# Attention softmax scaling folded into the masked row reduction, and the queues of the final output stores

A Trainium2 kernel in Tile, reviewed for correctness before it was run.

## The reference

~~~python
import jax, jax.numpy as jnp
from jax import lax
import numpy as np
D_MODEL = 2048
BATCH = 1
SEQ = 256
DEPTH = 2
PLE_DIM = 256
POOL_EXPAND = 2
E_POOL = POOL_EXPAND * D_MODEL
POOL_WINDOWS = (2, 4, 8, 16)
N_POOL_GROUPS = len(POOL_WINDOWS)
G_POOL = E_POOL // N_POOL_GROUPS
N_HEADS = D_MODEL // 128
Q_RANK = 512
KV_RANK = 512
NOPE_DIM = 128
ROPE_DIM = 64
V_DIM = 128
QK_DIM = NOPE_DIM + ROPE_DIM
E_MLA = N_HEADS * V_DIM
ROPE_THETA = 10000.0
Q_BLOCK = 128
SM_SCALE = QK_DIM ** -0.5
NEG_INF = -1e30
EPS = 1e-6
N_POOL_LAYERS = (DEPTH + 1) // 2
N_MLA_LAYERS = DEPTH // 2
MLA_IN_DIM = Q_RANK + KV_RANK + ROPE_DIM + E_MLA
kernel_name = "hybrid_pool_mla_sandwich_ple"
def rms_norm(x, g):
    xf = x.astype(jnp.float32)
    y = xf * lax.rsqrt(jnp.mean(xf * xf, axis=-1, keepdims=True) + EPS)
    return (y * g.astype(jnp.float32)).astype(x.dtype)
def rope(x, cos, sin):
    x1, x2 = jnp.split(x.astype(jnp.float32), 2, axis=-1)
    out = jnp.concatenate([x1 * cos - x2 * sin, x2 * cos + x1 * sin], axis=-1)
    return out.astype(x.dtype)
def pool_mixer(xn, w_in, w_group, scale, w_out):
    B, S, _ = xn.shape
    z = xn @ w_in
    u, g = jnp.split(z, 2, axis=-1)
    uf = u.astype(jnp.float32)
    csum = jnp.concatenate([jnp.zeros((B, 1, E_POOL), jnp.float32), jnp.cumsum(uf, axis=1)], axis=1)
    t = jnp.arange(S)
    pooled = []
    for j, w in enumerate(POOL_WINDOWS):
        sl = slice(j * G_POOL, (j + 1) * G_POOL)
        c = csum[:, :, sl]
        lagged = jnp.concatenate([jnp.zeros((B, w - 1, G_POOL), jnp.float32), c[:, :S - w + 1]], axis=1)
        count = jnp.minimum(t + 1, w).astype(jnp.float32)[None, :, None]
        pooled.append((c[:, 1:] - lagged) / count - uf[:, :, sl])
    pooled = jnp.stack(pooled, axis=2).astype(xn.dtype)
    mixed = jnp.einsum('bsgc,gcd->bsgd', pooled, w_group).reshape(B, S, E_POOL)
    return (mixed * scale * jax.nn.silu(g)) @ w_out
def causal_block_attention(q, k, v):
    B, S, H, Dq = q.shape
    nb = S // Q_BLOCK
    qb = q.reshape(B, nb, Q_BLOCK, H, Dq).transpose(1, 0, 2, 3, 4)
    kpos = jnp.arange(S)
    def one_block(args):
        qi, blk = args
        qpos = blk * Q_BLOCK + jnp.arange(Q_BLOCK)
        s = jnp.einsum('bqhd,bkhd->bhqk', qi, k, preferred_element_type=jnp.float32) * SM_SCALE
        s = jnp.where(kpos[None, :] <= qpos[:, None], s, NEG_INF)
        pr = jax.nn.softmax(s, axis=-1).astype(v.dtype)
        return jnp.einsum('bhqk,bkhd->bqhd', pr, v)
    out = lax.map(one_block, (qb, jnp.arange(nb)))
    return out.transpose(1, 0, 2, 3, 4).reshape(B, S, H, V_DIM)
def mla_mixer(xn, cos, sin, w_in, q_norm, w_uq, kv_norm, w_ukv, w_out):
    B, S, _ = xn.shape
    z = xn @ w_in
    q_lat = z[..., :Q_RANK]
    kv_lat = z[..., Q_RANK:Q_RANK + KV_RANK]
    k_pe = z[..., Q_RANK + KV_RANK:Q_RANK + KV_RANK + ROPE_DIM]
    g = z[..., Q_RANK + KV_RANK + ROPE_DIM:]
    q = (rms_norm(q_lat, q_norm) @ w_uq).reshape(B, S, N_HEADS, QK_DIM)
    kv = (rms_norm(kv_lat, kv_norm) @ w_ukv).reshape(B, S, N_HEADS, NOPE_DIM + V_DIM)
    q_nope, q_pe = q[..., :NOPE_DIM], q[..., NOPE_DIM:]
    k_nope, v = kv[..., :NOPE_DIM], kv[..., NOPE_DIM:]
    q_pe = rope(q_pe, cos[:, :, None, :], sin[:, :, None, :])
    k_pe = rope(k_pe, cos, sin)
    q = jnp.concatenate([q_nope, q_pe], axis=-1)
    k = jnp.concatenate([k_nope, jnp.broadcast_to(k_pe[:, :, None, :], (B, S, N_HEADS, ROPE_DIM))], axis=-1)
    o = causal_block_attention(q, k, v).reshape(B, S, E_MLA)
    return (o * jax.nn.silu(g)) @ w_out
def setup_inputs(seed: int = 0) -> dict:
    key = jax.random.key(seed)
    ks = jax.random.split(key, 24)
    f32 = jnp.float32
    def nrm(k, shape, fan_in):
        return jax.random.normal(k, shape, f32) * (fan_in ** -0.5)
    def gain(k, shape):
        return 1.0 + 0.02 * jax.random.normal(k, shape, f32)
    offs = jax.random.randint(ks[2], (BATCH, 1), 0, 1024, dtype=jnp.int32)
    positions = offs + jnp.arange(SEQ, dtype=jnp.int32)[None, :]
    return {
        "x": jax.random.normal(ks[0], (BATCH, SEQ, D_MODEL), f32),
        "p": jax.random.normal(ks[1], (DEPTH, BATCH, SEQ, PLE_DIM), f32),
        "positions": positions,
        "pre_norm": gain(ks[3], (DEPTH, D_MODEL)),
        "post_norm": gain(ks[4], (DEPTH, D_MODEL)),
        "pool_w_in": nrm(ks[5], (N_POOL_LAYERS, D_MODEL, 2 * E_POOL), D_MODEL),
        "pool_w_group": nrm(ks[6], (N_POOL_LAYERS, N_POOL_GROUPS, G_POOL, G_POOL), G_POOL),
        "pool_scale": gain(ks[7], (N_POOL_LAYERS, E_POOL)),
        "pool_w_out": nrm(ks[8], (N_POOL_LAYERS, E_POOL, D_MODEL), E_POOL),
        "mla_w_in": nrm(ks[9], (N_MLA_LAYERS, D_MODEL, MLA_IN_DIM), D_MODEL),
        "mla_q_norm": gain(ks[10], (N_MLA_LAYERS, Q_RANK)),
        "mla_w_uq": nrm(ks[11], (N_MLA_LAYERS, Q_RANK, N_HEADS * QK_DIM), Q_RANK),
        "mla_kv_norm": gain(ks[12], (N_MLA_LAYERS, KV_RANK)),
        "mla_w_ukv": nrm(ks[13], (N_MLA_LAYERS, KV_RANK, N_HEADS * (NOPE_DIM + V_DIM)), KV_RANK),
        "mla_w_out": nrm(ks[14], (N_MLA_LAYERS, E_MLA, D_MODEL), E_MLA),
        "ple_norm": gain(ks[15], (DEPTH, D_MODEL)),
        "ple_w_gate": nrm(ks[16], (DEPTH, D_MODEL, D_MODEL), D_MODEL),
        "ple_w_proj": nrm(ks[17], (DEPTH, PLE_DIM, D_MODEL), PLE_DIM),
    }
def reference(x, p, positions, pre_norm, post_norm, pool_w_in, pool_w_group, pool_scale, pool_w_out,
              mla_w_in, mla_q_norm, mla_w_uq, mla_kv_norm, mla_w_ukv, mla_w_out,
              ple_norm, ple_w_gate, ple_w_proj):
    inv_freq = ROPE_THETA ** (-jnp.arange(0, ROPE_DIM, 2, dtype=jnp.float32) / ROPE_DIM)
    ang = positions.astype(jnp.float32)[..., None] * inv_freq
    cos, sin = jnp.cos(ang), jnp.sin(ang)
    h = x
    for i in range(DEPTH):
        xn = rms_norm(h, pre_norm[i])
        j = i // 2
        if i % 2 == 0:
            out = pool_mixer(xn, pool_w_in[j], pool_w_group[j], pool_scale[j], pool_w_out[j])
        else:
            out = mla_mixer(xn, cos, sin, mla_w_in[j], mla_q_norm[j], mla_w_uq[j],
                            mla_kv_norm[j], mla_w_ukv[j], mla_w_out[j])
        h = h + rms_norm(out, post_norm[i])
        gate = jax.nn.sigmoid(rms_norm(h, ple_norm[i]) @ ple_w_gate[i])
        h = h + (p[i] @ ple_w_proj[i]) * gate
    return h
_drawn_inputs = setup_inputs
def setup_inputs(seed=0):
    import zlib
    import numpy as np
    out = dict(_drawn_inputs(seed))
    spreads = {}
    factors = {'post_norm': 2.795,
     'pool_scale': 3.28,
     'mla_q_norm': 5.408,
     'mla_kv_norm': 4.137,
     'ple_norm': 22.946}
    for name, (base, spread) in spreads.items():
        noise = np.random.default_rng([zlib.crc32(name.encode()), seed]).standard_normal(out[name].shape)
        drawn = base * np.exp(spread * noise) if base else spread * noise
        out[name] = __import__('jax').numpy.asarray(drawn.astype(out[name].dtype))
    for name, factor in factors.items():
        out[name] = (out[name] * factor).astype(out[name].dtype)
    return out
~~~

## The kernel before

This version passed the check below.

~~~python
from contextlib import ExitStack
import numpy as np
import concourse.bass as bass
import concourse.tile as tile
from concourse import mybir
from concourse._compat import with_exitstack
F32 = mybir.dt.float32
F32R = mybir.dt.float32r
I32 = mybir.dt.int32
AF = mybir.ActivationFunctionType
ALU = mybir.AluOpType
AX = mybir.AxisListType
P = 128
D = 2048
T = 256
KD = D // P
E = 4096
GW = 1024
WINDOWS = (2, 4, 8, 16)
PLE = 256
H = 16
RQ = 512
RKV = 512
ROPE = 64
NOPE = 128
VD = 128
SM_SCALE = float((NOPE + ROPE) ** -0.5)
NEG = -1e30
EPS = 1e-6
THETA = 10000.0
PAD = 16
CH = 8
SLOTS = 52
N_TILES = 3248
KO_POOL = 4
RUN = 16
KO_GATE = 5
N_FREE = 2
KO_LAT = 5
KO_OUT = 5
TWO_PI = 6.283185307179586
C1 = 6.28125
C2 = 0.0019350051879882812
C3 = TWO_PI - C1 - C2
MAGIC = 12582912.0
V_PRE = (0, 80)
V_POST = (16, 96)
V_PLE = (32, 112)
V_SCALE = 48
V_Q = 128
V_KV = 132
NV = 136
K_INV = 0
K_SGN = 1
K_EDGE = (2, 3, 6, 13)
K_ZERO = 28
K_MASK = K_ZERO + P
K_ID = K_MASK + P
NK = K_ID + P
def _matrices(inp):
    mi = inp["mla_w_in"][0]
    kpe = mi[:, RQ + RKV : RQ + RKV + ROPE]
    uq = inp["mla_w_uq"][0].reshape(RQ, H, NOPE + ROPE)
    ukv = inp["mla_w_ukv"][0].reshape(RKV, H, NOPE + VD)
    w = {
        "pool_in": inp["pool_w_in"][0],
        "lat": mi[:, : RQ + RKV],
        "kpe": np.concatenate([kpe, kpe], 1),
        "mla_g": mi[:, RQ + RKV + ROPE :],
        "q_pe": uq[:, :, NOPE:].reshape(RQ, H * ROPE),
        "q_no": uq[:, :, :NOPE].reshape(RQ, H * NOPE),
        "k_no": ukv[:, :, :NOPE].reshape(RKV, H * NOPE),
        "v": ukv[:, :, NOPE:].reshape(RKV, H * VD),
        "out0": inp["pool_w_out"][0],
        "out1": inp["mla_w_out"][0],
    }
    for g in range(4):
        w[f"mix{g}"] = inp["pool_w_group"][0, g]
    for layer in range(2):
        w[f"proj{layer}"] = inp["ple_w_proj"][layer]
        w[f"gate{layer}"] = inp["ple_w_gate"][layer]
    return w
def _pack(inp, order):
    w = _matrices(inp)
    out = np.empty((N_TILES // CH, P, CH * P), np.float32)
    for i, (name, k, m) in enumerate(order):
        c, j = divmod(i, CH)
        out[c, :, j * P : (j + 1) * P] = w[name][k * P : (k + 1) * P, m * P : (m + 1) * P]
    return out
def _consts():
    c = np.zeros((P, NK), np.float32)
    inv = (THETA ** (-np.arange(0, ROPE, 2, dtype=np.float64) / ROPE)).astype(np.float32)
    c[:, K_INV] = np.tile(inv, 4)
    c[:, K_SGN] = np.tile(np.repeat(np.float32([-1.0, 1.0]), 32), 2)
    for w, at in zip(WINDOWS, K_EDGE):
        c[:, at : at + w - 1] = (w / np.arange(1, w, dtype=np.float64)).astype(np.float32)
    c[:, K_ID : K_ID + P] = np.eye(P, dtype=np.float32)
    q, k = np.arange(P)[:, None], np.arange(P)[None, :]
    c[:, K_MASK : K_MASK + P] = np.where(k <= q, 0.0, NEG).astype(np.float32)
    return c
@with_exitstack
def tile_trunk(ctx: ExitStack, tc: tile.TileContext, ws, xp, pp, pos, vec, cst, outT):
    nc = tc.nc
    n_chunks = ws.shape[0]
    one = ctx.enter_context(tc.tile_pool(name="one", bufs=1))
    wp = ctx.enter_context(tc.tile_pool(name="wp", bufs=1))
    ap = ctx.enter_context(tc.tile_pool(name="ap", bufs=1))
    psp = ctx.enter_context(tc.tile_pool(name="psp", bufs=8, space=bass.MemoryType.PSUM))
    uid = [0]
    def nm(s):
        uid[0] += 1
        return f"{s}_{uid[0]}"
    class InOrder:
        def __init__(self, engine, on):
            self.engine, self.on = engine, on
        def __getattr__(self, op):
            def emit(*a, **k):
                i = getattr(self.engine, op)(*a, **k)
                if self.on:
                    tc.keep_in_program_order(i)
            return emit
    pe, act, dve = InOrder(nc.tensor, True), InOrder(nc.scalar, False), InOrder(nc.vector, False)
    def in_order(on):
        act.on = dve.on = on
    def act_tile(dt=F32R):
        return ap.tile([P, 2 * T], dt, tag="act", name=nm("act"), bufs=SLOTS)
    halves = {}
    def f_tile(kind):
        t = halves.pop(kind, None)
        if t is not None:
            return t[:, T:]
        t = halves[kind] = act_tile(F32)
        return t[:, :T]
    def own_tile(tag, bufs):
        return ap.tile([P, T], F32, tag=tag, name=nm(tag), bufs=bufs)
    def tmp_tile():
        return own_tile("tmp", 6)
    def ps_tile():
        return psp.tile([P, 2 * T], F32, tag="ps", name=nm("ps"))
    class Weights:
        AHEAD_LOAD = 8
        AHEAD_SPLIT = 6
        def __init__(self):
            self.order = []
            self.raw, self.hl = {}, {}
            self.loaded = self.cut_to = 0
            self.rate = 2
        def load(self):
            c = self.loaded
            self.loaded += 1
            t = self.raw[c] = wp.tile([P, CH * P], F32, tag="raw", name=nm("raw"), bufs=4)
            for r in self.pieces(c):
                nc.sync.dma_start(t[:, r], ws[c][:, r])
        def cut(self):
            c = self.cut_to
            self.cut_to += 1
            hl = self.hl[c] = wp.tile([P, 2, CH * P], F32R, tag="hl", name=nm("hl"), bufs=8)
            for r in self.pieces(c):
                act.copy(hl[:, 0, r], self.raw[c][:, r])
            self.finish(c - 1)
        def finish(self, c):
            t = self.raw.pop(c, None)
            if t is not None:
                hl = self.hl[c]
                for r in self.pieces(c):
                    dve.tensor_tensor(hl[:, 1, r], t[:, r], hl[:, 0, r].bitcast(F32), ALU.subtract)
        def pieces(self, c):
            n = 2 if c < 2 else 1
            s = CH * P // n
            return [slice(i * s, (i + 1) * s) for i in range(n)]
        def run_ahead(self, n):
            c = len(self.order) // CH
            for _ in range(n):
                if self.cut_to < min(n_chunks, c + min(self.AHEAD_SPLIT, c) + 1):
                    self.cut()
        def take(self, *tiles):
            c, j = divmod(len(self.order), CH)
            n = len(tiles)
            assert j + n <= CH
            if j == 0:
                self.hl.pop(c - 1, None)
                while self.loaded < min(n_chunks, c + self.AHEAD_LOAD + 1):
                    self.load()
                while self.cut_to <= c:
                    self.cut()
                self.finish(c)
                self.run_ahead(self.rate)
            self.order += tiles
            r = slice(j * P, (j + n) * P)
            return self.hl[c][:, 0, r], self.hl[c][:, 1, r]
    W = Weights()
    vs = one.tile([P, NV], F32, name="vs")
    cs = one.tile([P, NK], F32, name="cs")
    ident = cs[:, K_ID : K_ID + P]
    ones = one.tile([P, P], F32, name="ones")
    nc.gpsimd.memset(ones, 1.0)
    mean_d = one.tile([P, 1], F32, name="mean_d")
    nc.gpsimd.memset(mean_d, 1.0 / D)
    mean_r = one.tile([P, 1], F32, name="mean_r")
    nc.gpsimd.memset(mean_r, 1.0 / RQ)
    def col(i):
        return vs[:, i : i + 1]
    def split(src, gain=None):
        t = act_tile()
        if gain is None:
            act.copy(t[:, :T], src)
            dve.tensor_tensor(t[:, T:], src, t[:, :T].bitcast(F32), ALU.subtract)
        else:
            act.activation(t[:, :T], src, AF.Copy, scale=gain)
            dve.scalar_tensor_tensor(
                t[:, T:], src, gain, t[:, :T].bitcast(F32), ALU.mult, ALU.subtract
            )
        return t
    wide = [False]
    def burst(steps, between=None):
        steps = [(ps, x, W.take(w), first, last) for ps, x, w, first, last in steps]
        wide[0] |= any(first for _, _, _, first, _ in steps)
        for i in range(2):
            for ps, x, (hi, lo), first, last in steps:
                start, stop = first and i == 0, last and i == 1
                if wide[0]:
                    pe.matmul(ps, hi, x, start=start, stop=stop)
                else:
                    pe.matmul(ps[:, :T], lo, x[:, :T], start=start, stop=stop)
            if i == 0:
                wide[0] = not wide[0]
                if between:
                    between()
    def linear(xs, name, m, between=None):
        ps = ps_tile()
        n = len(xs)
        for a in range(0, n, RUN):
            burst(
                [(ps, xs[k], (name, k, m), k == 0, k == n - 1) for k in range(a, min(n, a + RUN))],
                between if a + RUN >= n else None,
            )
        return ps
    def mm_short(ps, x, w, first, last):
        hi, lo = W.take(w)
        wide[0] = False
        pe.matmul(ps, hi, x[:, :T], start=first, stop=False)
        pe.matmul(ps, hi, x[:, T:], start=False, stop=False)
        pe.matmul(ps, lo, x[:, :T], start=False, stop=last)
    def linear_short(xs, name, m, halfway=None):
        ps = ps_tile()[:, :T]
        for k, x in enumerate(xs):
            if k == len(xs) // 2 and halfway:
                halfway()
            mm_short(ps, x, (name, k, m), k == 0, k == len(xs) - 1)
        return ps
    def outer_step(pss, x, name, k, n):
        burst([(ps, x, (name, k, m), k == 0, k == n - 1) for m, ps in enumerate(pss)])
    def whole(ps, out):
        t = tmp_tile()
        act.copy(t, ps[:, T:])
        dve.tensor_tensor(out, ps[:, :T], t, ALU.add)
        return out
    def add_square(acc, t, first):
        if first:
            act.activation(acc, t, AF.Square)
        else:
            s = tmp_tile()
            act.activation(s, t, AF.Square)
            dve.tensor_tensor(acc, acc, s, ALU.add)
    def rstd_steps(groups, mean):
        n = 2 * len(groups)
        def small(dt=F32):
            return ap.tile([P, 4], dt, tag="small", name=nm("small"), bufs=8)[:, :n]
        ps = ps_tile()
        for g, accs in enumerate(groups):
            for b in range(2):
                c = 2 * g + b
                pe.matmul(ps[:, c : c + 1], accs[0][:, b * P : (b + 1) * P], mean, start=True, stop=True)
        m = small()
        dve.tensor_scalar(m, ps[:, :n], EPS, None, ALU.add)
        y = small(I32)
        dve.tensor_scalar(y, m.bitcast(I32), -0.5, 1597463007.0, ALU.mult, ALU.add)
        y = y.bitcast(F32)
        for _ in range(3):
            t, u, z = small(), small(), small()
            dve.tensor_tensor(t, y, y, ALU.mult)
            dve.scalar_tensor_tensor(u, t, -0.5, m, ALU.mult, ALU.mult)
            dve.scalar_tensor_tensor(z, u, 1.5, y, ALU.add, ALU.mult)
            y = z
        yield None
        ps = ps_tile()
        rs = []
        for g in range(len(groups)):
            for b in range(2):
                c = 2 * g + b
                o = g * T + b * P
                pe.transpose(ps[:, o : o + P], y[:, c : c + 1].to_broadcast([P, P]), ident)
        for g in range(len(groups)):
            r = own_tile("rstd", 3)
            act.copy(r, ps[:, g * T : (g + 1) * T])
            rs.append(r)
        yield rs
    in_order(True)
    W.rate = 0
    early = one.tile([P, 1], F32, name="early")
    act.activation(early, mean_d, AF.Copy, scale=mean_r)
    x_t = []
    def load_x(queue, j):
        t = act_tile(F32)
        x_t.extend([t[:, :T], t[:, T:]])
        queue.dma_start(t, xp[:, 2 * j : 2 * j + 2, :])
    t = act_tile(F32)
    x_t += [t[:, :T], t[:, T:]]
    nc.sync.dma_start(t[:, :T], xp[:, 0, :])
    nc.sync.dma_start(vs, vec)
    W.load()
    nc.sync.dma_start(t[:, T:], xp[:, 1, :])
    for j in range(1, 4):
        load_x(nc.sync, j)
        W.load()
    u_buf = [one.tile([P, PAD + T], F32, name=f"u{i}") for i in range(2)]
    for t in u_buf:
        nc.gpsimd.memset(t[:, :PAD], 0.0)
    n_u = [0]
    def pooled(ps, rs, g):
        w = WINDOWS[g]
        u = u_buf[n_u[0] % len(u_buf)]
        n_u[0] += 1
        t = whole(ps, tmp_tile())
        dve.tensor_tensor(u[:, PAD:], t, rs, ALU.mult)
        s, n = u, PAD + T
        step = 1
        while step < w:
            z = ap.tile([P, PAD + T], F32, tag="win", name=nm("win"), bufs=2)
            lo = 2 * step - 1
            dve.tensor_tensor(z[:, lo:], s[:, lo:], s[:, lo - step : n - step], ALU.add)
            s = z
            step *= 2
        e = K_EDGE[g]
        dve.tensor_tensor(
            s[:, PAD : PAD + w - 1], s[:, PAD : PAD + w - 1], cs[:, e : e + w - 1], ALU.mult
        )
        d = tmp_tile()
        dve.scalar_tensor_tensor(d, s[:, PAD:], 1.0 / w, u[:, PAD:], ALU.mult, ALU.subtract)
        return split(d)
    def silu_gate(ps, rs):
        t = whole(ps, tmp_tile())
        dve.tensor_tensor(t, t, rs, ALU.mult)
        s = f_tile("sg")
        act.activation(s, t, AF.Silu)
        return s
    xs, pss = [], [ps_tile() for _ in range(KO_POOL)]
    for k in range(KD):
        xs.append(split(x_t[k], col(V_PRE[0] + k)))
        outer_step(pss, xs[k], "pool_in", k, KD)
        if len(x_t) < D // P:
            load_x(act, len(x_t) // 2)
        if k == KD // 2:
            nc.sync.dma_start(cs, cst)
        if k == 12:
            W.rate = 1
    acc = [own_tile("acc", 4) for _ in range(2)]
    for k in range(KD):
        add_square(acc[k % 2], x_t[k], k < 2)
        if k % 4 == 1:
            W.run_ahead(1)
    dve.tensor_tensor(acc[0], acc[0], acc[1], ALU.add)
    rs = None
    gated = []
    for g in range(4):
        pl = []
        if g == 0:
            st = rstd_steps([acc[:1]], mean_d)
            def bcast():
                nonlocal rs
                [rs] = next(st)
                W.rate = 2
            pss.append(linear(xs, "pool_in", KO_POOL))
            pss.append(linear(xs, "pool_in", KO_POOL + 1, lambda: next(st)))
            pss.append(linear(xs, "pool_in", KO_POOL + 2, bcast))
            in_order(False)
            for ps in pss:
                pl.append(pooled(ps, rs, g))
        while len(pl) < 8:
            pl.append(pooled(linear(xs, "pool_in", 8 * g + len(pl)), rs, g))
        sg = [silu_gate(linear(xs, "pool_in", 32 + 8 * g + i), rs) for i in range(8)]
        for i in range(8):
            ps = linear(pl, f"mix{g}", i)
            t = whole(ps, tmp_tile())
            dve.scalar_tensor_tensor(t, t, col(V_SCALE + 8 * g + i), sg[i], ALU.mult, ALU.mult)
            gated.append(split(t))
    def load_p(layer):
        t = act_tile(F32)
        nc.sync.dma_start(t, pp[layer])
        return [split(t[:, :T]), split(t[:, T:])]
    def load_h():
        h = []
        for j in range(KD // 2):
            t = act_tile(F32)
            nc.sync.dma_start(t, xp[:, 2 * j : 2 * j + 2, :])
            h += [t[:, :T], t[:, T:]]
        return h
    pi = ap.tile([P, T], I32, tag="tmp", name="pi", bufs=6)
    nc.gpsimd.dma_start(pi, pos.partition_broadcast(P))
    cosT = one.tile([P, T], F32, name="cosT")
    sinT = one.tile([P, T], F32, name="sinT")
    def angles():
        a, n, nh, r = (tmp_tile() for _ in range(4))
        dve.tensor_copy(a, pi)
        dve.tensor_scalar(a, a, cs[:, K_INV : K_INV + 1], None, ALU.mult)
        dve.tensor_scalar(n, a, 1.0 / TWO_PI, MAGIC, ALU.mult, ALU.add)
        dve.tensor_scalar(n, n, -MAGIC, None, ALU.add)
        dve.tensor_scalar(nh, n, MAGIC * 4096.0, None, ALU.add)
        dve.tensor_scalar(nh, nh, -MAGIC * 4096.0, None, ALU.add)
        dve.tensor_tensor(n, n, nh, ALU.subtract)
        for c in (C1, C2, C3):
            for q in (nh, n):
                dve.scalar_tensor_tensor(a, q, -c, a, ALU.mult, ALU.add)
        pi_f = float(np.nextafter(np.float32(np.pi), np.float32(0)))
        dve.tensor_scalar(a, a, pi_f, -pi_f, ALU.min, ALU.max)
        act.activation(sinT, a, AF.Sin, scale=cs[:, K_SGN : K_SGN + 1])
        dve.tensor_scalar(r, a, -1.0, None, ALU.mult)
        dve.tensor_tensor(r, r, a, ALU.max)
        dve.tensor_scalar(r, r, -1.0, TWO_PI / 4, ALU.mult, ALU.add)
        act.activation(cosT, r, AF.Sin)
    def mixer_end(layer, src, h, pss):
        name = f"out{layer}"
        o, acc, sq = [], own_tile("acc", 4), None
        for m in range(KD):
            if m == 4:
                ps_ = load_p(layer)
            if m == 6 and h is None:
                h = load_h()
            if m == 8 and layer == 0:
                angles()
            gain = col(V_POST[layer] + m)
            t = f_tile("o")
            o.append(t)
            if m == KD - 1:
                ps = linear_short(src, name, m)
                sq = tmp_tile()
                act.activation(sq, ps, AF.Square)
                act.activation(t, ps, AF.Copy, scale=gain)
                continue
            whole(pss[m] if m < len(pss) else linear(src, name, m), t)
            add_square(acc, t, m == 0)
            act.activation(t, t, AF.Copy, scale=gain)
        proj = []
        def proj_tiles(n):
            for _ in range(n):
                t = f_tile("proj")
                act.copy(t, linear_short(ps_, f"proj{layer}", len(proj)))
                proj.append(t)
        in_order(True)
        W.rate = 0
        dve.tensor_tensor(acc, acc, sq, ALU.add)
        proj_tiles(2)
        st = rstd_steps([[acc]], mean_d)
        next(st)
        proj_tiles(2)
        W.run_ahead(1)
        proj_tiles(3)
        [rs] = next(st)
        acc2 = [own_tile("acc", 4) for _ in range(2)]
        xs, pss, ts = [], [], []
        for i in range(KD + 2):
            if i < KD:
                t = tmp_tile()
                ts.append(t)
                dve.tensor_tensor(t, o[i], rs, ALU.mult)
            if 1 <= i <= KD:
                k = i - 1
                dve.tensor_tensor(h[k], h[k], ts[k], ALU.add)
                xs.append(act_tile())
                act.activation(xs[k][:, :T], h[k], AF.Copy, scale=col(V_PLE[layer] + k))
                if k < 2:
                    proj_tiles(2)
            if i >= 2:
                k = i - 2
                if k == 0:
                    pss = [ps_tile() for _ in range(KO_GATE)]
                dve.scalar_tensor_tensor(
                    xs[k][:, T:], h[k], col(V_PLE[layer] + k), xs[k][:, :T].bitcast(F32), ALU.mult, ALU.subtract
                )
                outer_step(pss, xs[k], f"gate{layer}", k, KD)
                if k == 6:
                    W.rate = 1
        for k in range(KD):
            add_square(acc2[k % 2], h[k], k < 2)
            if k in (1, 4, 7, 10):
                W.run_ahead(1)
            if k == 4:
                for m in range(N_FREE):
                    pss[m] = whole(pss[m], f_tile("z"))
            if k % 2 == 1 and k > 4 and len(proj) < KD:
                proj_tiles(1)
        dve.tensor_tensor(acc2[0], acc2[0], acc2[1], ALU.add)
        nxt = []
        st = rstd_steps([acc2[:1]], mean_d)
        rs2 = None
        def bcast():
            nonlocal rs2
            [rs2] = next(st)
            W.rate = 2
        for f in (None, lambda: next(st), bcast):
            pss.append(linear(xs, f"gate{layer}", len(pss), f))
        in_order(False)
        for m in range(KD):
            z = tmp_tile()
            if m < N_FREE:
                ps = pss[m]
            elif m < KD - 1:
                ps = whole(pss[m] if m < len(pss) else linear(xs, f"gate{layer}", m), z)
            else:
                ps = linear_short(xs, f"gate{layer}", m)
            n = P if layer == 1 and m == KD - 1 else T
            parts = [slice(i, i + n) for i in range(0, T, n)]
            for c in parts:
                dve.tensor_tensor(z[:, c], ps[:, c], rs2[:, c], ALU.mult)
                act.activation(z[:, c], z[:, c], AF.Sigmoid)
            for c in parts:
                dve.tensor_tensor(z[:, c], proj[m][:, c], z[:, c], ALU.mult)
                dve.tensor_tensor(h[m][:, c], h[m][:, c], z[:, c], ALU.add)
            if layer == 0:
                nxt.append(split(h[m], col(V_PRE[1] + m)))
            else:
                for c in parts:
                    nc.sync.dma_start(outT[m][:, c], h[m][:, c])
        return h, nxt
    h, xs = mixer_end(0, gated, None, [])
    def rope(x, out):
        sw = tmp_tile()
        for b in range(4):
            s = b ^ 1
            act.copy(sw[32 * b : 32 * b + 32, :], x[32 * s : 32 * s + 32, :])
        t = tmp_tile()
        dve.tensor_tensor(t, x, cosT, ALU.mult)
        dve.tensor_tensor(sw, sw, sinT, ALU.mult)
        dve.tensor_tensor(out, t, sw, ALU.add)
        return out
    pss = [ps_tile() for _ in range(KO_LAT)]
    for k in range(KD):
        outer_step(pss, xs[k], "lat", k, KD)
    acc = [own_tile("acc", 4) for _ in range(2)]
    for k in range(KD):
        add_square(acc[k % 2], h[k], k < 2)
    dve.tensor_tensor(acc[0], acc[0], acc[1], ALU.add)
    st = rstd_steps([acc[:1]], mean_d)
    rs = None
    def bcast():
        nonlocal rs
        [rs] = next(st)
    pss.append(linear(xs, "lat", KO_LAT))
    pss.append(linear(xs, "lat", KO_LAT + 1, lambda: next(st)))
    pss.append(linear(xs, "lat", KO_LAT + 2, bcast))
    lat, accs = [], [own_tile("acc", 4), own_tile("acc", 4)]
    def latent(m):
        ps = pss[m] if m < len(pss) else linear(xs, "lat", m)
        t = whole(ps, tmp_tile())
        z = f_tile("lat")
        dve.tensor_tensor(z, t, rs, ALU.mult)
        add_square(accs[m // 4], z, m % 4 == 0)
        lat.append(z)
    for m in range(8):
        latent(m)
    def normed(i, r, gain):
        out = []
        for m in range(4):
            z = lat[4 * i + m]
            dve.tensor_tensor(z, z, r, ALU.mult)
            out.append(split(z, col(gain + m)))
        return out
    t = whole(linear(xs, "kpe", 0), tmp_tile())
    kraw = f_tile("k")
    dve.tensor_tensor(kraw, t, rs, ALU.mult)
    kro = f_tile("k")
    rope(kraw, kro)
    def with_split(x, a, b):
        n = b - a
        t = act_tile()[:, : 2 * n] if n == T else f_tile("parts").bitcast(F32R)
        act.copy(t[:, :n], x[:, a:b])
        dve.tensor_tensor(t[:, n:], x[:, a:b], t[:, :n].bitcast(F32), ALU.subtract)
        return x, (t[:, :n], t[:, n:])
    _, kpe = with_split(kro, 0, T)
    sg = []
    def gates(n):
        for _ in range(n):
            sg.append(silu_gate(linear(xs, "mla_g", len(sg)), rs))
    gates(3)
    st = rstd_steps([[a] for a in accs], mean_r)
    next(st)
    gates(2)
    r_q, r_kv = next(st)
    ql = normed(0, r_q, V_Q)
    kvl = normed(1, r_kv, V_KV)
    qr = []
    def halves_of(r):
        u = act_tile()
        for i in range(2):
            own, other = slice(64 * i, 64 * i + 64), slice(64 - 64 * i, 128 - 64 * i)
            c = slice(T * i, T * i + T)
            act.copy(u[own, c], r[own, :])
            dve.tensor_tensor(u[other, c], r[own, :], u[own, c].bitcast(F32), ALU.subtract)
        return u
    def rope_q(n):
        for _ in range(n):
            if len(qr) < H // 2:
                t = whole(linear(ql, "q_pe", len(qr)), tmp_tile())
                qr.append(halves_of(rope(t, tmp_tile())))
    gates(1)
    while len(sg) < H:
        gates(1)
        rope_q(1)
    v = {}
    BLOCKS = ((0, P), (P, 2 * P))
    def values(g):
        pss = [ps_tile(), ps_tile()]
        wide[0] = True
        for k in range(4):
            hi, lo = W.take(*[("v", k, 4 * g + i) for i in range(4)])
            for b, ps in enumerate(pss):
                xh = kvl[k][:, b * P : (b + 1) * P]
                xl = kvl[k][:, T + b * P : T + (b + 1) * P]
                pe.matmul(ps, xh, hi, start=k == 0, stop=False)
                pe.matmul(ps, xl, hi, start=False, stop=False)
                pe.matmul(ps, xh, lo, start=False, stop=k == 3)
        hi, lo = act_tile(), act_tile()
        act.copy(hi, pss[0])
        dve.tensor_tensor(lo, pss[0], hi.bitcast(F32), ALU.subtract)
        t = act_tile(F32)
        act.copy(t, pss[1])
        v[g] = (hi, lo), t
    def product(out, a, b, first, last):
        (ah, al), (bh, bl) = a, b
        pe.matmul(out, ah, bh, start=first, stop=False)
        pe.matmul(out, ah, bl, start=False, stop=False)
        pe.matmul(out, al, bh, start=False, stop=last)
    def scores(h, qn, kn):
        ps = ps_tile()
        (qf, qs), (kf, ks) = qn, kn
        q = qr[h // 2][:, T * (h % 2) : T * (h % 2) + T]
        pe.matmul(ps[:, :P], qf[:, :P], kf[:, :P], start=True, stop=False)
        for k in kpe:
            pe.matmul(ps[:, :P], q[:, :P], k[:, :P], start=False, stop=False)
        d = ps[:, P : 3 * P]
        product(d, qs, ks, False, False)
        for i, k in enumerate(kpe):
            pe.matmul(d, q[:, P:], k, start=False, stop=i == 1)
        mx = ap.tile([P, 2], F32, tag="mx", name=nm("mx"), bufs=4)
        sm = ap.tile([P, 2], F32, tag="mx", name=nm("mx"), bufs=4)
        pr = act_tile(F32)
        for b, (o, n) in enumerate(BLOCKS):
            dve.tensor_tensor_reduce(
                pr[:, o : o + n], ps[:, o : o + n], cs[:, K_ID - n : K_ID], 1.0, -3e38,
                ALU.add, ALU.max, mx[:, b : b + 1],
            )
        dve.tensor_scalar(mx, mx, -SM_SCALE, None, ALU.mult)
        for b, (o, n) in enumerate(BLOCKS):
            act.activation(
                pr[:, o : o + n], pr[:, o : o + n], AF.Exp,
                bias=mx[:, b : b + 1], scale=SM_SCALE, accum_out=sm[:, b : b + 1],
            )
        dve.reciprocal(sm, sm)
        for b, (o, n) in enumerate(BLOCKS):
            dve.tensor_scalar(
                pr[:, o : o + n], pr[:, o : o + n], sm[:, b : b + 1], None, ALU.mult
            )
        return pr
    def flip(pr):
        ps = ps_tile()
        for b in range(3):
            pe.transpose(ps[:, b * P : (b + 1) * P], pr[:, b * P : (b + 1) * P], ident)
        t, f = act_tile(), f_tile("pt")
        act.copy(t[:, :T], ps[:, :T])
        act.copy(f[:, :P], ps[:, T : 3 * P])
        dve.tensor_tensor(t[:, T:], ps[:, :T], t[:, :T].bitcast(F32), ALU.subtract)
        return (t[:, :T], t[:, T:]), f[:, :P]
    def attend(h, pt):
        po = ps_tile()[:, :T]
        g, c = divmod(h, 4)
        vc = slice(c * VD, (c + 1) * VD)
        vs_, vf = v[g]
        product(po, [t[:, vc] for t in vs_], pt[0], True, False)
        pe.matmul(po[:, P:], vf[:, vc], pt[1], start=False, stop=True)
        z = tmp_tile()
        dve.tensor_tensor(z, po, sg[h], ALU.mult)
        return split(z)
    gated = []
    pss = None
    n_out = 0
    def out_steps(n):
        nonlocal n_out
        for _ in range(n):
            outer_step(pss, gated[n_out], "out1", n_out, H)
            n_out += 1
    qn, kn, prs, pts = {}, {}, {}, {}
    for i in range(H + 4):
        if i < H:
            if i % 4 == 0:
                values(i // 4)
            qn[i] = with_split(whole(linear(ql, "q_no", i), f_tile("qn")), P, T)
            kn[i] = with_split(whole(linear(kvl, "k_no", i), f_tile("kn")), 0, T)
        else:
            if i == H:
                pss = [ps_tile() for _ in range(KO_OUT)]
            out_steps(3)
        if 3 <= i < H + 3:
            pts[i - 3] = flip(prs.pop(i - 3))
        if i >= 4:
            gated.append(attend(i - 4, pts.pop(i - 4)))
        if 1 <= i <= H:
            prs[i - 1] = scores(i - 1, qn.pop(i - 1), kn.pop(i - 1))
    out_steps(H - n_out)
    mixer_end(1, gated, h, pss)
    assert len(W.order) == N_TILES
    return W.order
def kernel(**inputs):
    import concourse.bacc as bacc
    from concourse.bass_utils import run_bass_kernel_spmd
    a = {n: np.asarray(v) for n, v in inputs.items()}
    def vec(x):
        return x.reshape(-1, P).T
    vecs = [
        a["pre_norm"][0], a["post_norm"][0], a["ple_norm"][0], a["pool_scale"][0],
        a["pre_norm"][1], a["post_norm"][1], a["ple_norm"][1], a["mla_q_norm"][0], a["mla_kv_norm"][0],
    ]
    arrays = {
        "xp": np.ascontiguousarray(a["x"][0].T.reshape(KD, P, T).transpose(1, 0, 2)),
        "pp": np.ascontiguousarray(a["p"][:, 0].transpose(0, 2, 1).reshape(2, 2, P, T).transpose(0, 2, 1, 3)),
        "pos": np.ascontiguousarray(a["positions"].reshape(T)),
        "vec": np.ascontiguousarray(np.concatenate([vec(x) for x in vecs], 1)),
        "cst": _consts(),
    }
    nc = bacc.Bacc("TRN2", target_bir_lowering=False, num_devices=1)
    ws = nc.dram_tensor("ws", (N_TILES // CH, P, CH * P), F32, kind="ExternalInput").ap()
    aps = [
        nc.dram_tensor(n, x.shape, mybir.dt.from_np(x.dtype), kind="ExternalInput").ap()
        for n, x in arrays.items()
    ]
    out = nc.dram_tensor("outT", (KD, P, T), F32, kind="ExternalOutput").ap()
    with tile.TileContext(nc, schedule_with_timeline_sim=True) as tc:
        order = tile_trunk(tc, ws, *aps, out)
    arrays["ws"] = _pack(a, order)
    r = run_bass_kernel_spmd(nc, [arrays], core_ids=[0])
    o = r.results[0]["outT"].reshape(D, T)
    return np.ascontiguousarray(o.T).reshape(1, T, D)
~~~

## The change

The per-head softmax sheds one Vector instruction. The fused mask-and-reduce now scales the scores by `-SM_SCALE` and takes a row minimum, so `mx` comes out as the negated scaled maximum and feeds `Exp` directly as its bias, with `scale=-1.0` restoring the sign. At the kernel's tail, the two column halves of the last output tile are stored from the Sync and Scalar queues, so the second store need not be issued behind the first.

~~~diff
--- before.py
+++ after.py
@@ -518,10 +518,10 @@
                 dve.tensor_tensor(h[m][:, c], h[m][:, c], z[:, c], ALU.add)
             if layer == 0:
                 nxt.append(split(h[m], col(V_PRE[1] + m)))
             else:
-                for c in parts:
-                    nc.sync.dma_start(outT[m][:, c], h[m][:, c])
+                for c, queue in zip(parts, (nc.sync, nc.scalar)):
+                    queue.dma_start(outT[m][:, c], h[m][:, c])
         return h, nxt
     h, xs = mixer_end(0, gated, None, [])
     def rope(x, out):
         sw = tmp_tile()
@@ -645,16 +645,15 @@
         sm = ap.tile([P, 2], F32, tag="mx", name=nm("mx"), bufs=4)
         pr = act_tile(F32)
         for b, (o, n) in enumerate(BLOCKS):
             dve.tensor_tensor_reduce(
-                pr[:, o : o + n], ps[:, o : o + n], cs[:, K_ID - n : K_ID], 1.0, -3e38,
-                ALU.add, ALU.max, mx[:, b : b + 1],
+                pr[:, o : o + n], ps[:, o : o + n], cs[:, K_ID - n : K_ID], -SM_SCALE, 3e38,
+                ALU.add, ALU.min, mx[:, b : b + 1],
             )
-        dve.tensor_scalar(mx, mx, -SM_SCALE, None, ALU.mult)
         for b, (o, n) in enumerate(BLOCKS):
             act.activation(
                 pr[:, o : o + n], pr[:, o : o + n], AF.Exp,
-                bias=mx[:, b : b + 1], scale=SM_SCALE, accum_out=sm[:, b : b + 1],
+                bias=mx[:, b : b + 1], scale=-1.0, accum_out=sm[:, b : b + 1],
             )
         dve.reciprocal(sm, sm)
         for b, (o, n) in enumerate(BLOCKS):
             dve.tensor_scalar(
~~~

## The check

The check is the build for the chip, then a run in the instruction-level simulator with its race detector on. The run must end, and the outputs must be finite and agree with the reference within bounds. The ways it can end:

A. it passes
B. a data race: two accesses to the same memory (SBUF, PSUM or DRAM) that nothing orders, a PSUM bank conflict among them
C. a semaphore race: a wait that different increments can meet, or an increment or clear that is not ordered with a wait and can change what the wait sees
D. deadlock or hang: instructions wait on each other for ever, whether the build finds the cycle, the simulator stops, or the run times out
E. NaN or inf turns up in an output or on the way
F. wrong values: finite, but they differ from the reference by more than the check allows
G. a read of memory that was never written or still holds another tile's data, or an access out of bounds
H. the build refuses the kernel: no space, an operand or instruction that the hardware rules do not allow, or a check of the builder such as low-precision accumulation
I. the chip stops the program with an error

## The review, before the run

**Softmax algebra (least trusted place).** The old call passed `1.0, -3e38, ALU.add, ALU.max`. This reads as a scale on the combined value and a seed for the reduction. The new call passes `-SM_SCALE, 3e38, ALU.add, ALU.min`.
- If the operation is `out = (in0 op0 in1) * scale` and the reduction runs over `out`, then `pr = -c(s + mask)`, with c = 192^-0.5 ≈ 0.0722.
- Then `mx = min(pr) = -c·max(s + mask)`.
- The Trainium skill's page "ScalarE: Activation LUTs" gives ACTIVATE as `func(scale * in + bias)`. The exponent is therefore `-pr + mx = c·s - c·max`, the same as before. The row maximum gives exactly 0.

The old scale of 1.0 does not show where the multiplication falls, so two other readings need working out.
- If the scale acted on `in0` before the add, masked entries would be -1e30 and win the minimum. Masked positions would get weight 1, which is finite and wrong.
- If the reduction took the unscaled sum, `mx` would be -1e30 on masked rows. Every exponential would be 0, and `reciprocal(sm)` would give inf.

The sign flip paired with `min` fits only the first reading, which is also the natural one for a scale on a fused result. Acceptance of `min` as the reducing operation is the other unproved point. `ALU.min` is already used in `angles()`, but not as a reduction.

**Mask and seed.** The mask slice is unchanged: 128 mask columns for block 0, and 128 zeros plus the mask for block 1. Masked entries become about +7.2e28, which is finite and never the minimum. Their exponent is about -7.2e28, so `Exp` gives 0. The seed 3e38 is below the fp32 maximum and above every entry. The diagonal is always allowed, so each row sum is at least about 1.

**Rounding.** The scaled score is now rounded once before the activation. Scaled scores are of the order of tens, so the exponent error is around 1e-6. That is harmless.

**Ordering on `mx`.** The Vector engine writes columns 0 and 1 through the accumulator output. ScalarE now reads them directly through `bias=mx[:, b : b + 1]`. The old reader was a Vector `tensor_scalar`. The accumulator output is a declared operand on a pool tile, so a cross-engine wait is derived. The opposite direction, ScalarE `accum_out=sm` into `dve.reciprocal(sm, sm)`, already relied on this. Both columns are written before use.

**Slots.** `mx` and `sm` share a tag with four buffers, two per head, and their first writes keep the order `mx` then `sm`. The last reader of `mx` is still the activation. `pr` and PSUM lifetimes do not change, and TensorE order is fixed by `keep_in_program_order`. Removing an instruction adds no cycle.

**Output stores.** For layer 1 with m < 15, `parts` has one slice. `zip` then yields only `nc.sync`, and the full 256 columns are stored. For m = 15 there are two 128-column slices and two queues, so nothing is dropped.
- The two stores name disjoint columns of `outT[m]` and of `h[m]`, so they need no mutual order. They were separate DMAs before as well, and the skill's page "DMA: Bandwidth & Descriptors" says sharing a queue does not order completion.
- Each store waits for the Vector add that produced its columns.
- The Scalar queue already carries `load_x(act, ...)`, so DMA issue from there is proven. The store follows both sigmoids, so no circular wait forms.
- `h[m]` is not rewritten afterwards.

**Hardware rules.** The fused reduce still has one PSUM input, one SBUF input and an SBUF output, all starting at partition 0. No new shapes or dtypes appear. The activation keeps an immediate scale and a [P,1] bias.

Chances: A 83%, B 3%, C 1%, D 2%, E 2%, F 4%, G 1%, H 3%, I 1%.

Forecast: A

## The result

The version passed the check. It also gave the right result on a Trainium2 chip.

## An earlier try

An earlier version of this change produced NaN or inf:

~~~text
NonfiniteError: small_2042_11273 has 248 nonfinite elements, 96.875%
~~~

From that version to this one:

~~~diff
--- before.py
+++ after.py
@@ -273,12 +273,15 @@
                 pe.matmul(ps[:, c : c + 1], accs[0][:, b * P : (b + 1) * P], mean, start=True, stop=True)
         m = small()
         dve.tensor_scalar(m, ps[:, :n], EPS, None, ALU.add)
-        y, t, u, z = (small() for _ in range(4))
-        dve.tensor_scalar(y, ps[:, :n], EPS, -0.5, ALU.add, ALU.mult)
-        dve.tensor_tensor(t, y, y, ALU.mult)
-        dve.scalar_tensor_tensor(u, t, -0.5, m, ALU.mult, ALU.mult)
-        dve.scalar_tensor_tensor(z, u, 1.5, y, ALU.add, ALU.mult)
-        y = z
+        y = small(I32)
+        dve.tensor_scalar(y, m.bitcast(I32), -0.5, 1597463007.0, ALU.mult, ALU.add)
+        y = y.bitcast(F32)
+        for _ in range(3):
+            t, u, z = small(), small(), small()
+            dve.tensor_tensor(t, y, y, ALU.mult)
+            dve.scalar_tensor_tensor(u, t, -0.5, m, ALU.mult, ALU.mult)
+            dve.scalar_tensor_tensor(z, u, 1.5, y, ALU.add, ALU.mult)
+            y = z
         yield None
         ps = ps_tile()
         rs = []
~~~

## Which parts matter

Each of these was run through the same check:

- the change without its part at lines 522 to 523 (from `for c in parts:`) of the kernel before: passed the check
- the change without its part at lines 649 to 652 (from `pr[:, o : o + n], ps[:, o : o + n], cs[:, K_ID - n : K_ID], 1.0, -3e38`) of the kernel before: produced NaN or inf ("NonfiniteError: dt.float32@act_1648_9268_set:[[512, 128], [1, 128]]_acted has 10606 nonfinite elements, 64.73388671875%")
- the change without its part at lines 656 to 656 (from `bias=mx[:, b : b + 1], scale=SM_SCALE, accum_out=sm[:, b : b + 1],`) of the kernel before: produced NaN or inf ("NonfiniteError: dt.float32@act_1648_9268_set:[[512, 128], [1, 128]]_acted has 8128 nonfinite elements, 49.609375%")

## Why

**The scale acts on the masked sum.** The reduce now passes `-SM_SCALE, 3e38` and `ALU.add, ALU.min`. Write c for `SM_SCALE`, about 0.0722. With `pr = -c(s + mask)`, the minimum is `mx = -c·max(s + mask)`. The activation then uses `bias=mx[:, b : b + 1], scale=-1.0`, so its exponent is `c·s - c·max`. This is at most 0, and it is 0 at the row maximum.

The run without the line 656 part confirms this reading. That run keeps the new reduce and restores `scale=SM_SCALE`. It found 8128 nonfinite elements in a 128 by 128 set. The strictly upper triangle holds 128·127/2 = 8128 entries, which is exactly the masked set.
- A masked `pr` of about +7.2e28, times 0.0722, gives `Exp` an infinite result. Unmasked entries stay finite.
- Had the scale multiplied only the scores before the add, masked entries would be -1e30 and `Exp` would give 0.
- Had the minimum been taken over unscaled sums, `mx` would be -1e30 on masked rows and `Exp` would again give 0.

Neither other reading produces 8128 infinities.

**The two softmax edits stand or fall together.** The run without the lines 649 to 652 part restores the `max` reduce and `dve.tensor_scalar(mx, mx, -SM_SCALE, None, ALU.mult)` but keeps `scale=-1.0`. Masked entries of -1e30 become +1e30 in the exponent and overflow. The run reports 10606 nonfinite elements, 2478 more than the masked count. Those extra entries fit causal scores so negative that `-s - c·max` overflows `Exp`.

**The seed matters too.** With `min`, leaving -3e38 would set `mx` to -3e38. Every exponential would be 0, and `dve.reciprocal(sm, sm)` would give inf (not run). The new 3e38 lies above the largest masked value.

**Ordering on `mx`.** The Vector reduce writes `mx[:, b : b + 1]`, and ScalarE reads it as a bias. Both are named operands on a pool tile, so a wait between the engines is derived. Each head takes two of the four `mx` buffers, and the last reader of `mx` is still the activation. The race detector raised nothing.

**Output stores.** The loop is `zip(parts, (nc.sync, nc.scalar))`. For layer 1, `parts` holds one slice for m below 15 and two for m = 15, so the two queues cover every slice. A smaller `n`, giving four slices, would leave two unstored, with no error from `zip` (not run). Each store reads columns of `h[m]` finished by its own Vector add, and the two write disjoint columns of `outT[m]`. The run without this part also passed, so correctness does not depend on it.

**The earlier try.** It failed outside both areas, in `rstd_steps`. It replaced the bit-pattern seed with `EPS, -0.5, ALU.add, ALU.mult`, so y = -m/2, and ran one Newton step. The result is z = -(m/2)(1.5 - m³/8). At m = 1 that is -0.6875 instead of 1, and for large m it grows like m⁴/16. Repeated norms can then overflow. The message names a `small` tile, and only `rstd_steps` makes those; which call made this one was not traced. The present version has the seed `-0.5, 1597463007.0` and three steps, identical to the passing kernel.

**Not settled.** The runs do not show whether the change is faster, or how large the rounding difference from scaling before the activation is.

## On a chip

The result states that this version was also right on a Trainium2 chip, so the values are settled for that run. A missing wait would matter on a chip: the Trainium skill's page "VectorE: DVE Perf Modes" reports that a freshly written per-partition statistic is read stale on the chip when no semaphore separates two consecutive Vector instructions. Nothing shown gives the time saved.

## The review in hindsight

The forecast was right. The deciding step was to write the reduce as `(in0 op0 in1) * scale`, carry it through `scale=-1.0`, and work out the competing readings: "The sign flip paired with `min` fits only the first reading". The run without the line 656 part later supported this with its count of exactly 8128. The check that `zip` drops no slice was also sound, and the passing run of the whole change agrees.

One modest gap remains. The review called the first reading "the natural one" and left it as the point least proved. It did not work out what a half-applied edit would do, although the mask of -1e30 shows it at once: with the sign of only one side changed, masked entries enter `Exp` as huge positive numbers.

## What to carry to other kernels

When a scale or sign is moved from one instruction into another, check the scale, the reducing operation, its seed and the consumer's scale as one unit, and follow a masked entry through all of them. Here either half of the softmax edit alone sent masked entries to infinity. A count of bad elements can point to the faulty set: 8128 is exactly the size of the strict upper triangle of a 128 by 128 block. A Newton iteration also needs a seed near the root: the earlier try, with one step from a crude seed, ended in nonfinite values.
